# A change to a kernel

A Trainium2 kernel in raw Bass. Each change is traced through the code before it is run; then its result is given, and at the end why.

## The inputs

From the reference program:

~~~python
D_MODEL = 1024
BATCH = 1
SEQ = 256
DEPTH = 2
DEC_BATCH = 8
DEC_SEQ = 16
PAST_LEN = 256
CHUNK = 64
N_META = 16
HEAD_DIM = 64
N_HEADS_A = D_MODEL // (2 * HEAD_DIM)
N_HEADS_B = D_MODEL // (2 * HEAD_DIM)
N_KV_B = 2
GROUP_B = N_HEADS_B // N_KV_B
WINDOW = 128
WINDOW_CHUNKS = WINDOW // CHUNK
Q_BLOCK = 128
D_FF = 2816
N_EXPERTS = 8
TOP_K = 2
MOE_FF = 1408
EPS = 1e-6
NEG = -1e30
WIDTH_A = N_HEADS_A * HEAD_DIM
WIDTH_B = N_HEADS_B * HEAD_DIM
KV_WIDTH_B = N_KV_B * HEAD_DIM
OFF_QA = 0
OFF_KA = OFF_QA + WIDTH_A
OFF_VA = OFF_KA + WIDTH_A
OFF_FA = OFF_VA + WIDTH_A
OFF_QB = OFF_FA + N_HEADS_A
OFF_KB = OFF_QB + WIDTH_B
OFF_VB = OFF_KB + KV_WIDTH_B
IN_COLS = OFF_VB + KV_WIDTH_B
N_DENSE = (DEPTH + 1) // 2
N_MOE = DEPTH // 2
kernel_name = 'hybrid_fox_swa_stream_step'
_drawn_inputs = setup_inputs
def setup_inputs(seed: int = 0) -> dict:
    key = jax.random.key(seed)
    ks = jax.random.split(key, 28)
    f32 = jnp.float32
    def nrm(k, shape, scale=1.0):
        return jax.random.normal(k, shape, f32) * scale
    swa_rows = min(WINDOW, PAST_LEN)
    return {
        'x_prompt': nrm(ks[0], (BATCH, SEQ, D_MODEL)),
        'x_sample': nrm(ks[1], (DEC_BATCH, DEC_SEQ, D_MODEL)),
        'cache_fox_k': nrm(ks[2], (DEPTH, DEC_BATCH, PAST_LEN, N_HEADS_A, HEAD_DIM)),
        'cache_fox_v': nrm(ks[3], (DEPTH, DEC_BATCH, PAST_LEN, N_HEADS_A, HEAD_DIM)),
        'cache_fox_logf': jax.nn.log_sigmoid(2.0 + nrm(ks[4], (DEPTH, DEC_BATCH, PAST_LEN, N_HEADS_A))),
        'cache_swa_k': nrm(ks[5], (DEPTH, DEC_BATCH, swa_rows, N_KV_B, HEAD_DIM)),
        'cache_swa_v': nrm(ks[6], (DEPTH, DEC_BATCH, swa_rows, N_KV_B, HEAD_DIM)),
        'meta_tokens': nrm(ks[7], (N_META, D_MODEL)),
        'g_attn': 1.0 + nrm(ks[8], (DEPTH, D_MODEL), 0.05),
        'w_in': nrm(ks[9], (DEPTH, D_MODEL, IN_COLS), D_MODEL ** -0.5),
        'b_f': 2.0 + nrm(ks[10], (DEPTH, N_HEADS_A), 0.1),
        'qn_a': 1.0 + nrm(ks[11], (DEPTH, HEAD_DIM), 0.05),
        'kn_a': 1.0 + nrm(ks[12], (DEPTH, HEAD_DIM), 0.05),
        'qn_b': 1.0 + nrm(ks[13], (DEPTH, HEAD_DIM), 0.05),
        'kn_b': 1.0 + nrm(ks[14], (DEPTH, HEAD_DIM), 0.05),
        'sinks': nrm(ks[15], (DEPTH, N_HEADS_B)),
        'w_out': nrm(ks[16], (DEPTH, D_MODEL, D_MODEL), D_MODEL ** -0.5),
        'g_ffn': 1.0 + nrm(ks[17], (DEPTH, D_MODEL), 0.05),
        'w_gate': nrm(ks[18], (N_DENSE, D_MODEL, D_FF), D_MODEL ** -0.5),
        'w_up': nrm(ks[19], (N_DENSE, D_MODEL, D_FF), D_MODEL ** -0.5),
        'w_down': nrm(ks[20], (N_DENSE, D_FF, D_MODEL), D_FF ** -0.5),
        'w_router': nrm(ks[21], (N_MOE, D_MODEL, N_EXPERTS), D_MODEL ** -0.5),
        'b_router': nrm(ks[22], (N_MOE, N_EXPERTS), 0.01),
        'we_gate': nrm(ks[23], (N_MOE, N_EXPERTS, D_MODEL, MOE_FF), D_MODEL ** -0.5),
        'we_up': nrm(ks[24], (N_MOE, N_EXPERTS, D_MODEL, MOE_FF), D_MODEL ** -0.5),
        'we_down': nrm(ks[25], (N_MOE, N_EXPERTS, MOE_FF, D_MODEL), MOE_FF ** -0.5),
    }
def setup_inputs(seed=0):
    import zlib
    import numpy as np
    out = dict(_drawn_inputs(seed))
    spreads = {}
    factors = {'sinks': 2.748}
    for name, (base, spread) in spreads.items():
        noise = np.random.default_rng([zlib.crc32(name.encode()), seed]).standard_normal(out[name].shape)
        drawn = base * np.exp(spread * noise) if base else spread * noise
        out[name] = jnp.asarray(drawn.astype(out[name].dtype))
    for name, factor in factors.items():
        out[name] = (out[name] * factor).astype(out[name].dtype)
    return out
~~~

## The kernel

This version passes the check below. Parts that the changes do not touch are left out, as marked.

~~~python
from contextlib import ExitStack
import numpy as np
import concourse.bass as bass
from concourse import mybir
ALU = mybir.AluOpType
ACT = mybir.ActivationFunctionType
F32 = mybir.dt.float32
F32R = mybir.dt.float32r
U32 = mybir.dt.uint32
I32 = mybir.dt.int32
AX_X = mybir.AxisListType.X
P = 128
DEPTH = 2
D = 1024
KD = D // P
HD = 64
NMETA, SEQ = 16, 256
# ... lines 18 to 20 left out
T = TP + TSM
PAST = 256
CHUNK = 64
H = 8
# ... lines 25 to 27 left out
E = 8
MFF = 1408
MCH = MFF // P
MBLK = 4
MB = MFF // MBLK
# ... lines 33 to 40 left out
MD0 = 5
QT = [(0, NMETA), (NMETA, 128), (NMETA + 128, 128), (TP, TSM)]
TM = T - NMETA
# ... lines 44 to 50 stand in the diff
for _n, _w in (("g_attn", KD), ("g_ffn", KD), ("qn_a", 1), ("kn_a", 1), ("qn_b", 1), ("kn_b", 1), ("b_f", H),
               ("sink", 16), ("b_r", E)):
    PC[_n] = _o
    _o += _w
NPAR = _o
# ... lines 56 to 58 left out
def shape_tables():
    f = np.float32
    ident = np.eye(P, dtype=f)
# ... lines 62 to 96 left out
    first = np.broadcast_to((np.arange(E)[None, :] < np.arange(E)[:, None]).reshape(1, 64), (P, 64))
    tokid = (np.arange(NT) * P)[None, :] + p[:, None]
    parts = [("ident", ident), ("pm", pm), ("ones", np.ones((P, P))),
             ("mean", np.full((P, P), 1.0 / D)),
             ("negtri", negtri), ("newtri", newtri), ("cmask", cmask), ("mmask", mmask), ("smask", smask), ("dist", dist),
             ("negslope", negslope), ("bmask", bmask), ("tris", tri_strict), ("iota", iota), ("first", first),
# ... lines 103 to 114 left out
def unit_plan():
# ... lines 116 to 137 left out
    for n, u in enumerate(units):
# ... lines 139 to 145 left out
NCOL = NPAIR * 3 + 1
# ... lines 147 to 151 left out
SQ_PER_LAYER = 2 * KD + NCOL
LAG = 4
VCOL, VHALF = H * HD + P + H, (H * HD + P + H) // 2
VWID, DWID, MGW = 2 * VCOL, FCH // 2 * P, KD // 2 * MB
# ... lines 156 to 174 left out
def build(nc, xT, params, w_vf, w_col, w_o, w_gu, w_d, w_egu, w_ed0, w_ed1, w_r, ck_fox, cv_fox, clf,
          ck_swa, cv_swa, tables, o_kfox, o_vfox, o_lf, o_kswa, o_vswa, o_y):
    with ExitStack() as ctx:
        def sb(name, shape, dt=F32):
            return ctx.enter_context(nc.sbuf_tensor(name, shape, dt))
# ... lines 180 to 186 stand in the diff
        PARTS = 2 * KD * T
        AREA = 2 * FCH * T + PARTS
        area_at = nc.sbuf_base + (-nc.sbuf_base) % 64
        sb("area_fence", [P, AREA + 16])
        def place(name, o, shape, dt=F32):
            n = int(np.prod(shape[1:]))
            assert o + n <= AREA, (name, o + n)
            return nc.alloc_sbuf_tensor_at(name, shape, dt, offset=area_at + 4 * o), o + n
        hT = sb("hT", [P, KD, T])
        parts_at = [0, AREA - PARTS]
        aH = [place(f"aH{x}", o, [P, KD, T], F32R)[0] for x, o in enumerate(parts_at)]
        aL = [place(f"aL{x}", o + KD * T, [P, KD, T], F32R)[0] for x, o in enumerate(parts_at)]
# ... lines 199 to 201 left out
        raw = sb("raw", [P, RAW, PIECE])
        WH = sb("WH", [P, SPL, PIECE], F32R)
        WL = sb("WL", [P, SPL, PIECE], F32R)
        tab = sb("tab", [P, NTAB])
        nf_smp = sb("nf_smp", [P, 2, 384])
        par = sb("par", [P, NPAR])
        gq = sb("gq", [P, 2])
        nsink = sb("nsink", [P, 16])
        sq = sb("sq", [P, 2, T])
        rt = sb("rt", [P, 2, T])
        rs = sb("rs", [P, 2, T])
        sqsum = rt[:, 1, :]
        prob = sb("prob", [P, 4, 384])
        eps_ms = prob[:, :, :].rearrange("p n k -> p (n k)")[:, 4 * 384 - T:]
        probT = sb("probT", [P, 3, 384])
        small = sb("small", [P, 32])
        eps_col = sb("eps_col", [P, 1])
        lf = sb("lf", [P, 4, H])
        lz = sb("lz", [P, 4, H])
        le = sb("le", [P, 4, H])
        aT, _ = place("aT", 0, [P, KD, T])
        (qk, qbd, v_tok, vb_tok, NFp, NFs, clf_sb, lbd, kc, vc, ksw, vsw, nf_pmt, osm) = ([None] * DEPTH for _ in range(14))
        for l in range(DEPTH):
            _o = PARTS if l == 0 else 0
            qk[l], _o = place(f"qk{l}", _o, [P, NCOL, T])
            qbd[l], _o = place(f"qbd{l}", _o, [P, 8, 256])
            v_tok[l], _o = place(f"v_tok{l}", _o, [P, 4, 512])
            vb_tok[l], _o = place(f"vb_tok{l}", _o, [P, 4, P])
            NFp[l], _o = place(f"NFp{l}", _o, [P, TP])
            NFs[l], _o = place(f"NFs{l}", _o, [P, 384])
            clf_sb[l], _o = place(f"clf_sb{l}", _o, [P, 2, 64])
            lbd[l], _o = place(f"lbd{l}", _o, [P, 64])
            kc[l], _o = place(f"kc{l}", _o, [P, 2048])
            vc[l], _o = place(f"vc{l}", _o, [P, 2048])
            ksw[l], _o = place(f"ksw{l}", _o, [P, 1024])
            vsw[l], _o = place(f"vsw{l}", _o, [P, 1024])
            nf_pmt[l], _o = place(f"nf_pmt{l}", _o, [P, 2 * TP])
# ... lines 239 to 245 stand in the diff
        onehot, _o = place("onehot", _o, [P, 2, TM], F32R)
        cmp1, _o = place("cmp1", _o, [P, NT, 64])
        cmp2, _o = place("cmp2", _o, [P, NT, 64])
        _c = _o
        ctk, _ = place("ctk", _o, [P, NT, D])
        xTH, _o = place("xTH", _o, [P, KD, P], F32R)
        xTL, _o = place("xTL", _o, [P, KD, P], F32R)
        mTH, _o = place("mTH", _o, [P, MCH, P], F32R)
        mTL, _o = place("mTL", _o, [P, MCH, P], F32R)
        yo, _ = place("yo", _o, [P, NT, D])
        y12 = [place("y12_0", 0, [P, NT, D])[0], place("y12_1", _c, [P, NT, D])[0]]
        wr = sb("wr", [P, KD, E])
        lg = sb("lg", [P, NT, E])
        rank = sb("rank", [P, NT, E])
        gate = sb("gate", [P, NT, E])
        mem = sb("mem", [P, NT, E])
        rtc, rsc = sb("rtc", [P, 4, E]), sb("rsc", [P, 4, E])
        sel1 = sb("sel1", [P, NT, E])
        sel2 = sb("sel2", [P, NT, E])
        posm = sb("posm", [P, NT, E])
# ... lines 266 to 271 stand in the diff
        gidx = sb("gidx", [P, 1], U32)
        didx = sb("didx", [P, 1], U32)
        cnt = sb("cnt", [1, 8])
        cnt_i = sb("cnt_i", [1, 2], I32)
# ... lines 276 to 281 left out
        ident, pm, ones, mean = (table(x) for x in ("ident", "pm", "ones", "mean"))
# ... lines 283 to 290 left out
        first, tokid, tok2 = table("first"), table("tokid"), table("tok2")
        raw_full = [sem(f"raw_full{i}") for i in range(RAW)]
        moe_full = [sem(f"moe_full{i}") for i in range(MRAW)]
        hi_ready, lo_ready, piece_done = sem("hi_ready"), sem("lo_ready"), sem("piece_done")
        aH_ready, aL_ready, yH_ready = sem("aH_ready"), sem("aL_ready"), sem("yH_ready")
        htmp_ready, hH_ready = sem("htmp_ready"), sem("hH_ready")
        xTH_ready, xTL_ready, mTH_ready, mTL_ready = (sem(x) for x in ("xTH_ready", "xTL_ready", "mTH_ready", "mTL_ready"))
        x_loaded = [sem(f"x_loaded{k}") for k in range(KD)]
        tab0_loaded, tab_loaded = sem("tab0_loaded"), sem("tab_loaded")
        em_ready, sqe_ready, us_ready, gs_ready = sem("em_ready"), sem("sqe_ready"), sem("us_ready"), sem("gs_ready")
        act_passed, dve_passed, pool_passed = sem("act_passed"), sem("dve_passed"), sem("pool_passed")
# ... lines 302 to 308 stand in the diff
        sq_ready, sq_used, mean_done = sem("sq_ready"), sem("sq_used"), sem("mean_done")
        root_ready, recip_ready, a_ready = sem("root_ready"), sem("recip_ready"), sem("a_ready")
        za_ready, ze_ready, zl_ready, logf_ready = (sem(x) for x in ("za_ready", "ze_ready", "zl_ready", "logf_ready"))
# ... lines 312 to 321 left out
        h_added = sem("h_added")
# ... lines 323 to 326 left out
        ctT_done, ctk_stored = sem("ctT_done"), sem("ctk_stored")
# ... lines 328 to 331 left out
        gidx_ready, didx_ready, xg_loaded, xgT_done = (sem(x) for x in ("gidx_ready", "didx_ready", "xg_loaded", "xgT_done"))
        msilu_ready, mh_ready, mhT_done = sem("msilu_ready"), sem("mh_ready"), sem("mhT_done")
# ... lines 334 to 359 left out
        def split_high(p, it=None, per=0):
# ... lines 361 to 367 left out
            nc.scalar.activation(WH[:, p % SPL, 0:w], landing(p), ACT.Copy).then_inc(hi_ready, 1)
# ... lines 369 to 377 left out
        def _(sp):
# ... lines 379 to 444 left out
            def load_moe(src, m, it=None):
# ... lines 446 to 448 left out
                elif m >= RAW:
# ... lines 450 to 453 left out
            def load_expert(e, x, n):
                if x % MPER < 16:
                    src = w_egu[bass.ds(e * 16 + x % MPER, 1)].rearrange("o p n -> (o p) n")
                else:
                    m, hf = DOWN[x - 16]
                    src = (w_ed1 if hf else w_ed0)[bass.ds(e * 4 + m, 1)].rearrange("o p n -> (o p) n")
# ... lines 460 to 468 stand in the diff
                with sp.If(most > r * P):
                    with sp.Fori(0, E - 1) as e:
                        for x in range(MPRE, MPER):
# ... lines 472 to 483 left out
                                sp.dma_start(y12[hf][:, x, :], y_rows[hf][1 + 2 * P * x:1 + 2 * P * (x + 1), :].rearrange(
                                    "(t w) d -> t (w d)", w=2)).then_inc(y12_loaded[hf][x], 16)
        @block.gpsimd
# ... lines 487 to 493 stand in the diff
                    else:
                        pool.wait_ge(sq_used, i0 + k)
                        nc.gpsimd.tensor_tensor(sqsum, sqsum, sq[:, (i0 + k) % 2, :], ALU.add).then_inc(sq_used, 1)
            for l in range(DEPTH):
# ... lines 498 to 506 left out
                for i, (t0, r) in enumerate(QT):
                    pool.dma_start(o_vfox[l, t0:t0 + r, :], v_tok[l][0:r, i, :]).then_inc(out_done, 16)
                    pool.dma_start(o_vswa[l, t0:t0 + r, :], vb_tok[l][0:r, i, :]).then_inc(out_done, 16)
                pool.wait_ge(logf_ready, l + 1)
                for i, (t0, r) in enumerate(QT):
                    pool.dma_start(o_lf[l, t0:t0 + r, :], lf[0:r, i, :]).then_inc(out_done, 16)
                pool.wait_ge(qbd_zeroed, l + 1)
                def add_eps(x):
                    i = l * SQ_PER_LAYER + KD + x
                    pool.wait_ge(em_ready, l + 1)
                    pool.wait_ge(sq_ready, i + 1)
                    nc.gpsimd.tensor_tensor(sq[:, i % 2, :], sq[:, i % 2, :], eps_ms, ALU.add).then_inc(sqe_ready, 1)
                def finish(x):
# ... lines 520 to 528 left out
                    elif c < 8:
# ... lines 530 to 534 left out
                for x, c in enumerate(COLS):
# ... lines 536 to 544 left out
                for j, u in enumerate(BY_LAYER[l]):
# ... lines 546 to 552 left out
                    nc.gpsimd.tensor_scalar(prob[0:rows, n % 4, 0:keys], prob[0:rows, n % 4, 0:keys],
                                            small[0:rows, 12 + n % 4:13 + n % 4], None, ALU.mult).then_inc(norm_ready, 1)
                sum_squares(l, 1)
            def store_rows(e, n):
# ... lines 557 to 559 left out
                for hf in range(2):
                    pool.wait_ge(my_copied[hf], n + 1)
                    pool.sem_inc(pool_passed, 1)
                    nc.gpsimd.indirect_dma_start(
                        out=y_rows[hf][:, :], out_offset=bass.IndirectOffsetOnAxis(ap=didx[:, 0:1], axis=0),
                        in_=yev[:, 512 * hf:512 * hf + 512], in_offset=None, bounds_check=2 * TM, oob_is_err=False
                        ).then_inc(my_stored[hf], 16)
                for hf in range(2):
                    pool.wait_ge(my_stored[hf], n * 16 + 16)
# ... lines 569 to 575 stand in the diff
                pool.sem_inc(pool_passed, 1)
# ... lines 577 to 582 stand in the diff
            pool.wait_ge(cnt_ready, 1)
            most = pool.value_load(cnt_i[0:1, 0:1], min_val=0, max_val=T)
            with pool.Fori(0, MAXR) as r:
# ... lines 586 to 599 left out
        def _(pe):
            mm = nc.tensor.matmul
            def mm3(out, aw, bw, start, stop):
                mm(out, aw[0], bw[0], start=start, stop=False)
                mm(out, aw[0], bw[1], start=False, stop=False)
                return mm(out, aw[1], bw[0], start=False, stop=stop)
            def act_parts(x, k, t0=0, t1=T):
                return aH[x][:, k, t0:t1], aL[x][:, k, t0:t1]
# ... lines 608 to 611 left out
            def all_features(x, out, p, it=None, per=0, norm_i=None, t0=0):
                split(p, it, per)
                wh, wl = piece(p, KD)
                for k in range(KD):
                    if norm_i is not None:
                        act_split(norm_i, k)
                    last = mm3(out[:, t0:T], (wh[:, k, :], wl[:, k, :]), act_parts(x, k, t0), k == 0, k == KD - 1)
                last.then_inc(piece_done, 1)
            def norm(l, w):
                pe.wait_ge(sq_used, l * SQ_PER_LAYER + (KD + NCOL) * w + KD)
                mm(bank[6][:, 0:T], mean, sqsum, start=True, stop=True).then_inc(mean_done, 1)
            def logits(k):
                pe.wait_ge(a_ready, k + 1)
                for i, (t0, r) in enumerate(TT):
                    last = mm(bank[3 + i][:, 0:E], aT[:, k, t0:t0 + r], wr[:, k, :], start=(k == 0), stop=(k == KD - 1))
                return last
            def scores(u):
# ... lines 629 to 636 left out
                if u["what"] == "prompt":
                    h0, q0, k0 = 64 * u["h2"], u["q0"], u["k0"]
                    last = mm(S[0:rows, 0:keys], qk[l][h0:h0 + 64, qc, q0:q0 + rows], qk[l][h0:h0 + 64, kk, k0:k0 + keys],
                              start=True, stop=True)
                elif u["what"] == "meta":
                    for h2 in range(2):
                        h0 = 64 * h2
                        last = mm(S[32 * h2:32 * h2 + 32, 0:keys], qk[l][h0:h0 + 64, qc, 0:32], qk[l][h0:h0 + 64, kk, 0:keys],
# ... lines 645 to 712 left out
            for l in range(DEPTH):
                for i in range(4):
# ... lines 715 to 722 left out
                    for x, (t0, r) in enumerate(QT):
# ... lines 724 to 730 left out
                        if i == 3 and x == 0:
                            pe.wait_ge(sq_used, l * SQ_PER_LAYER + KD)
                            for y, (s0, _) in enumerate(QT):
                                col = mm(bank[0][:, 400 + E * y:400 + E * y + E], sqsum[:, s0:s0 + P], mean[:, 0:E], start=True, stop=True)
                            col.then_inc(mean_done, 1)
                    last.then_inc(piece_done, 1)
                def forget_sums():
# ... lines 738 to 748 left out
                    mm(bank[7][0:64, PAST:384], lbd[l][:, :], newtri, start=False, stop=True).then_inc(nf_done, 1)
                def head_mean(x):
# ... lines 751 to 756 left out
                    mm(bank[4 + x % 2][:, 0:T], pm, sq[:, i % 2, :], start=True, stop=True).then_inc(sq_used, 1)
# ... lines 758 to 775 left out
                for i in range(NU + LAG + 1):
                    if i == 0:
                        pe.wait_ge(nf_copied, 2 * (l + 1))
                    elif i == 1:
                        pe.wait_ge(col_done, l * NCOL + NCOL - 2)
                    elif i in (2, 3):
                        pe.wait_ge(colroot_ready, l * NCOL + NCOL - 3 + i)
                    elif i == LAG:
# ... lines 784 to 796 left out
                for m in range(KD):
                    if m >= 2:
                        pe.wait_ge(h_added, l * KD + m - 1)
                    all_features(l, bank[m % 2], AT["wo", l] + m, t0=0 if l < DEPTH - 1 else NMETA)
                    if m and l == DEPTH - 1:
                        logits(m - 1)
                if l % 2 == 0:
                    def chunk(c, it=None):
                        if c >= 2:
                            pe.wait_ge(us_ready, count(c - 1, it, CBODY))
                        for w in range(2):
                            if it is None and c == 0:
                                pe.wait_ge(h_added, (l + 1) * KD - 1 + w)
# ... lines 810 to 821 left out
                    for m in range(KD):
                        if m >= 4:
                            pe.wait_ge(h_added2, m - 3)
                        for hf in range(2):
# ... lines 826 to 828 left out
                            for c in range(FCH // 2):
                                o = (hf * (FCH // 2) + c) * T
                                last = mm3(bank[4 + m % 4][:, 0:T], (wh[:, c, :], wl[:, c, :]),
# ... lines 832 to 863 stand in the diff
                else:
                    pe.wait_ge(xg_loaded, n * 16 + 16)
                for k in range(4):
                    last = nc.tensor.transpose(bank[b][:, P * k:P * k + P], xg[:, P * (4 * hf + k):P * (4 * hf + k) + P], ident)
                last.then_inc(xgT_done, 1)
            def find_slots(n):
                for e in range(E):
                    pe.wait_ge(oneh_ready, n + (e + 1))
                    F = bank[5][:, 0:2] if e == 0 else bank[3][:, 2 * e:2 * e + 2]
                    for i in range(NT):
                        last = mm(F, onehot[:, e % 2, P * i:P * i + P], slot_of[:, i, e, :], start=(i == 0), stop=(i == NT - 1))
# ... lines 875 to 880 left out
            with pe.Fori(0, MAXR) as r:
                with pe.If(most > r * P):
                    with pe.Fori(0, E) as e:
                        n = r * E + e
                        def hidden_T(j):
                            pe.wait_ge(mh_ready, n * 4 + (j + 1))
                            if j in (1, 2):
                                pe.wait_ge(mTL_ready, n * 4 + j)
                            for x, c in enumerate(groups[j]):
                                last = nc.tensor.transpose(bank[0 if j == 3 else 4][:, P * x:P * x + P], mh[:, P * c:P * c + P], ident)
# ... lines 891 to 903 left out
                        pe.wait_ge(xTL_ready, n * 2 + 2)
                        for j in range(MBLK):
                            if j >= 2:
                                pe.wait_ge(mh_ready, n * 4 + (j - 1))
                            for w in range(2):
                                for hf in range(2):
# ... lines 910 to 912 left out
                                    for k in range(KD // 2):
                                        kk = hf * (KD // 2) + k
                                        last = mm3(bank[2 * (j % 2) + w][:, 0:MB], (xTH[:, kk, :], xTL[:, kk, :]),
# ... lines 916 to 943 left out
        def _(act):
            A = nc.scalar.activation
            def square(i, src):
                if i >= 2:
                    act.wait_ge(sq_used, i - 1)
                A(sq[:, i % 2, :], src, ACT.Square).then_inc(sq_ready, 1)
            def norm_square(l, w, k):
                if w:
                    act.wait_ge(h_added, l * KD + k + 1)
# ... lines 953 to 955 left out
            def part_high(i, k):
                g0 = PC["g_ffn" if i % 2 else "g_attn"]
                A(aH[(i + 1) // 2][:, k, :], hT[:, k, :], ACT.Copy, scale=par[:, g0 + k:g0 + k + 1]).then_inc(aH_ready, 1)
# ... lines 959 to 966 left out
            for l in range(DEPTH):
# ... lines 968 to 970 left out
                act.wait_ge(mean_done, 1 + 2 * l if l == 0 else 4)
                A(rtc[:, :, :].rearrange("p t e -> p (t e)"), bank[0][:, 400:400 + 4 * E], ACT.Sqrt, bias=eps_col[:, 0:1]
                  ).then_inc(root_ready, 1)
                act.wait_ge(recip_ready, 2 * l + 1)
                act.wait_ge(piece_done, v + 4)
                for i, (t0, r) in enumerate(QT):
                    A(v_tok[l][0:r, i, 0:VHALF], bank[i][0:r, 0:VHALF], ACT.Copy, scale=rsc[0:r, i, 0:1]).then_inc(va_copied, 1)
                split_high(v + 3 + SPL)
                act.wait_ge(za_ready, l + 1)
                A(le[:, :, :], le[:, :, :], ACT.Exp, scale=-1.0).then_inc(ze_ready, 1)
                act.wait_ge(ze_ready, l + 1)
                A(le[:, :, :], le[:, :, :], ACT.Ln, bias=1.0).then_inc(zl_ready, 1)
                def head_root(x):
                    act.wait_ge(sq_used, l * SQ_PER_LAYER + KD + x + 1)
                    if x >= 2:
                        act.wait_ge(colrecip_ready, l * NCOL + x - 1)
                    A(rt[:, x % 2, :], bank[4 + x % 2][:, 0:T], ACT.Sqrt).then_inc(colroot_ready, 1)
# ... lines 988 to 1003 left out
                def copy_T(u):
# ... lines 1005 to 1011 left out
                    else:
                        w = -(-keys // P) * P
                        last = A(probT[:, n % 3, 0:w], PT[:, 0:w], ACT.Copy)
                    last.then_inc(probT_copied, 1)
                def copy_samples(g):
                    act.wait_ge(av_done, last_sample_of_g[g] + 1)
                    A(osm[l][:, :], bank[1][:, 0:256], ACT.Copy).then_inc(osm_copied, 1)
                def take_samples(g):
                    act.wait_ge(osT_done, g + 1)
                    smp = bank[1][:, 256:512].rearrange("p (b h q) -> p b h q", b=BS, h=2)
                    for h2 in range(2):
                        last = A(aH[l][64 * h2:64 * h2 + 64, pair_tile(g), TP:T].rearrange("p (b q) -> p b q", b=BS),
                                 smp[64 * h2:64 * h2 + 64, :, h2, :], ACT.Copy)
                    last.then_inc(sH_ready, 1)
                def take_prompt(g):
                    act.wait_ge(av_done, last_of_g[g] + 1)
                    t0 = 0 if l < DEPTH - 1 else NMETA
                    A(aH[l][:, pair_tile(g), t0:TP], bank[0][:, t0:TP], ACT.Copy).then_inc(yH_ready, 1)
# ... lines 1030 to 1042 left out
                if l == DEPTH - 1:
                    A(rtc[:, 0, 0:1], eps_col[:, 0:1], ACT.Sqrt)
# ... lines 1045 to 1050 left out
                if l % 2 == 0:
                    act.wait_ge(mean_done, 3)
                    A(rt[:, 0, :], bank[6][:, 0:T], ACT.Sqrt, bias=eps_col[:, 0:1]).then_inc(root_ready, 1)
                    def chunk(c, it=None):
# ... lines 1055 to 1057 left out
                        A(sq[:, c % 2, :], sq[:, c % 2, :], ACT.Silu).then_inc(silu_ready, 1)
# ... lines 1059 to 1066 left out
                    for m in range(KD):
                        for hf in range(2):
                            split_high(AT["down"] + 2 * m + hf + SPL)
                        norm_square(l + 1, 0, m)
                        if m == 0:
                            act.wait_ge(par_loaded, 16 * (l + 2))
# ... lines 1073 to 1084 stand in the diff
                act.wait_ge(xgT_done, n * 2 + (hf + 1))
                A(xTH[:, 4 * hf:4 * hf + 4, :].rearrange("p k t -> p (k t)"), bank[b][:, :], ACT.Copy).then_inc(xTH_ready, 1)
            act.wait_ge(cnt_ready, 1)
# ... lines 1088 to 1090 left out
            with act.Fori(0, MAXR) as r:
                with act.If(most > r * P):
                    with act.Fori(0, E) as e:
                        n = r * E + e
                        M = AT["moe"] + SPL
                        def copy_hidden(j):
                            act.wait_ge(mhT_done, n * 4 + (j + 1))
                            c0, w = groups[j][0], len(groups[j])
                            A(mTH[:, c0:c0 + w, :].rearrange("p c t -> p (c t)"), bank[0 if j == 3 else 4][:, 0:P * w],
                              ACT.Copy).then_inc(mTH_ready, 1)
                        for j in range(MBLK):
# ... lines 1102 to 1110 stand in the diff
                                copy_hidden(j - 1)
                        with act.If(e < E - 1):
                            copy_tokens(n + 1, 0)
# ... lines 1114 to 1123 left out
                        A(yev[:, 0:512], bank[5][:, :], ACT.Copy).then_inc(my_copied[0], 1)
# ... lines 1125 to 1138 left out
        def _(dve):
            V = nc.vector
            nc.vector.memset(eps_col[:, 0:1], EPS).then_inc(eps_ready, 1)
            nc.vector.memset(lz[:, :, :], 0.0).then_inc(lz_zeroed, 1)
            nc.vector.memset(lg[:, :, :], 0.0).then_inc(lz_zeroed, 1)
            def part_low(i, k):
                g0 = PC["g_ffn" if i % 2 else "g_attn"]
                dve.wait_ge(aH_ready, i * KD + k + 1)
                V.scalar_tensor_tensor(aL[(i + 1) // 2][:, k, :], hT[:, k, :], par[:, g0 + k:g0 + k + 1],
                                       aH[(i + 1) // 2][:, k, :].bitcast(F32), ALU.mult, ALU.subtract).then_inc(aL_ready, 1)
# ... lines 1149 to 1154 left out
            for l in range(DEPTH):
                for x, nm in enumerate(("qn_a", "qn_b")):
                    V.tensor_scalar(gq[:, x:x + 1], par[:, PC[nm]:PC[nm] + 1], HD ** -0.5, None, ALU.mult)
                V.tensor_scalar(nsink[:, :], par[:, PC["sink"]:PC["sink"] + 16], -1.0, None, ALU.mult).then_inc(gains_ready, 1)
# ... lines 1159 to 1164 left out
                dve.wait_ge(root_ready, 2 * l + 1)
                V.reciprocal(rsc[:, :, :], rtc[:, :, :]).then_inc(recip_ready, 1)
# ... lines 1167 to 1169 left out
                for i, (t0, r) in enumerate(QT):
# ... lines 1171 to 1174 left out
                    V.tensor_scalar(vb_tok[l][0:r, i, :], bank[4 + i][0:r, rest:rest + P], by, None, ALU.mult).then_inc(vb_copied, 1)
                split_low(v + 3 + SPL)
                dve.wait_ge(vb_copied, 4 * (l + 1))
                V.scalar_tensor_tensor(le[:, :, :], lz[:, :, :], -1.0, lz[:, :, :], ALU.mult, ALU.max).then_inc(za_ready, 1)
# ... lines 1179 to 1181 left out
                V.tensor_tensor(lbd[l][:, :].rearrange("p (j b h) -> p j b h", j=NPAIR, b=BS),
                                bmask.rearrange("p (j b h) -> p j b h", j=NPAIR, b=BS),
                                lf[:, 3, :].rearrange("p (j h) -> p j h", j=NPAIR).unsqueeze(2).to_broadcast([P, NPAIR, BS, 2]),
                                ALU.mult).then_inc(lbd_ready, 1)
                def column(x):
                    if x + 1 < NCOL:
                        split_low(AT["col", l] + x + 1 + SPL)
                    if x < 0:
                        dve.wait_ge(mean_done, 2 if l == 0 else 5)
                        V.tensor_scalar(eps_ms, bank[6][:, 0:T], EPS, EPS * EPS, ALU.mult, ALU.add).then_inc(em_ready, 1)
# ... lines 1192 to 1199 left out
                    V.scalar_tensor_tensor(qk[l][:, c, :], bank[x % 4][:, 0:T], g, rs[:, x % 2, :],
                                           ALU.mult, ALU.mult).then_inc(col_done, 1)
# ... lines 1202 to 1210 left out
                def add_bias(u):
# ... lines 1212 to 1228 left out
                    else:
                        col = 2 if u["what"] == "meta" else 3 if u["what"] == "sample" else u["h2"]
                        V.scalar_tensor_tensor(S[0:rows, 0:keys], dist[0:rows, u["d0"]:u["d0"] + keys],
                                               negslope[0:rows, u["pr"], col:col + 1], S[0:rows, 0:keys],
                                               ALU.mult, ALU.add).then_inc(biased, 1)
# ... lines 1234 to 1278 left out
                def take_prompt(g):
                    dve.wait_ge(yH_ready, g + 1)
                    t0 = 0 if l < DEPTH - 1 else NMETA
# ... lines 1282 to 1308 left out
                for m in range(KD):
                    p = AT["wo", l] + m
                    dve.wait_ge(piece_done, p + 1)
                    t0 = 0 if l < DEPTH - 1 else NMETA
                    V.tensor_tensor(hT[:, m, t0:T], hT[:, m, t0:T], bank[m % 2][:, t0:T], ALU.add).then_inc(h_added, 1)
                    if l == DEPTH - 1:
                        dve.wait_ge(h_added, l * KD + m + 1)
                        V.tensor_scalar(aT[:, m, t0:T], hT[:, m, t0:T], par[:, PC["g_ffn"] + m:PC["g_ffn"] + m + 1], None,
                                        ALU.mult).then_inc(a_ready, 1)
# ... lines 1318 to 1321 left out
                if l % 2 == 0:
                    part_low(2 * l + 1, KD - 1)
                    dve.wait_ge(out_done, 16 * OUTS_PER_LAYER * (l + 1))
                    dve.wait_ge(root_ready, 2 * l + 2)
                    V.reciprocal(rs[:, 0, :], rt[:, 0, :]).then_inc(recip_ready, 1)
                    dve.wait_ge(recip_ready, 2 * l + 2)
                    def chunk(c, it=None):
# ... lines 1329 to 1331 left out
                        V.tensor_tensor(sq[:, c % 2, :], bank[2 * (c % 2)][:, 0:T], rs[:, 0, :], ALU.mult).then_inc(gs_ready, 1)
                        dve.wait_ge(piece_done, count(p + 2, it, 2 * CBODY))
                        up = rt[:, c % 2, :]
                        V.tensor_tensor(up, bank[2 * (c % 2) + 1][:, 0:T], rs[:, 0, :], ALU.mult).then_inc(us_ready, 1)
# ... lines 1336 to 1343 left out
                        V.tensor_tensor(high, sq[:, c % 2, :], up, ALU.mult).then_inc(hH_ready, 1)
                        V.tensor_tensor(up, sq[:, c % 2, :], up, ALU.mult).then_inc(htmp_ready, 1)
# ... lines 1346 to 1368 left out
                steps[0] += 1
                ins.then_inc(route, 1)
                dve.wait_ge(route, steps[0])
# ... lines 1372 to 1378 stand in the diff
            for i in range(NT):
                V.scalar_tensor_tensor(lg[:, i, :], bank[3 + i][:, 0:E], rsc[:, i, 0:1], br, ALU.mult, ALU.add).then_inc(route, 1)
            steps[0] = NT
# ... lines 1382 to 1388 left out
            step(V.tensor_tensor(cmp2[:, :, :], cmp2[:, :, :], first.unsqueeze(1).to_broadcast([P, NT, 64]), ALU.mult))
# ... lines 1390 to 1393 left out
            step(V.tensor_scalar(posm[:, :, :], mem[:, :, :], -1e6, 1e6, ALU.mult, ALU.add))
# ... lines 1395 to 1404 left out
            def find_slots(n, nth, after_first=None):
# ... lines 1406 to 1425 left out
                V.tensor_scalar(empty[:, 0:1], bank[5][:, 1:2], 0.5, float(OOB), ALU.is_lt, ALU.mult)
                V.tensor_scalar(empty[:, 1:E], found[:, :, 1], 0.5, float(OOB), ALU.is_lt, ALU.mult).then_inc(empty_ready, 1)
# ... lines 1428 to 1437 left out
            step(V.tensor_tensor(gate[:, :, :], gate[:, :, :], mem[:, :, :], ALU.mult))
            step(V.tensor_reduce(rden[:, 0:NT], gate[:, :, :], AX_X, ALU.add))
            step(V.reciprocal(rden[:, 4:4 + NT], rden[:, 0:NT]))
            step(V.tensor_tensor(gate[:, :, :], gate[:, :, :], rden[:, 4:4 + NT].unsqueeze(2).to_broadcast([P, NT, E]), ALU.mult))
            for w, sel in enumerate((sel1, sel2)):
                step(V.tensor_tensor(tmp8[:, :, :], gate[:, :, :], sel[:, :, :], ALU.mult))
# ... lines 1444 to 1449 stand in the diff
            dve.wait_ge(cnt_ready, 1)
            most = dve.value_load(cnt_i[0:1, 0:1], min_val=0, max_val=T)
            copy_tokens(0, 0)
            copy_tokens(0, 1, 4)
            with dve.Fori(0, MAXR) as r:
                with dve.If(most > r * P):
                    with dve.Fori(0, E) as e:
# ... lines 1457 to 1463 left out
                                            ALU.subtract).then_inc(mTL_ready, 1)
                        for j in range(MBLK):
                            for x in range(3):
# ... lines 1467 to 1474 stand in the diff
                        with dve.If(e < E - 1):
                            copy_tokens(n + 1, 0)
                        with dve.Else():
# ... lines 1478 to 1498 left out
            for hf in range(2):
                for x in range(NT):
# ... lines 1501 to 1503 left out
                    V.scalar_tensor_tensor(out, y[:, x, 0:512], gcol[:, x:x + 1], bank[YB[x][hf]][:, :],
                                           ALU.mult, ALU.add).then_inc(y_half, 1)
                    dve.wait_ge(y_half, NT * hf + x + 1)
                    V.scalar_tensor_tensor(out, y[:, x, 512:1024], gcol[:, NT + x:NT + x + 1], out,
                                           ALU.mult, ALU.add).then_inc(y_ready, 1)
def kernel(**inputs):
# ... lines 1510 to 1515 left out
    A = H * HD
    tok = np.concatenate([x["meta_tokens"], x["x_prompt"][0], x["x_sample"].reshape(TSM, D)], axis=0)
# ... lines 1518 to 1520 left out
    for l in range(DEPTH):
        w = x["w_in"][l]
        q_a, k_a, v_a, f_a, q_b, k_b, v_b = np.split(w, [A, 2 * A, 3 * A, 3 * A + H, 4 * A + H, 4 * A + H + P], axis=1)
# ... lines 1524 to 1529 left out
        rows = np.concatenate([np.arange(A)] + [A + pc for pc in pair_cols])
# ... lines 1531 to 1585 left out
~~~

## The check

Each version is built for the chip and then run in the instruction-level simulator with its race detector on. The run must end, and the outputs must be finite and agree with the reference within bounds. A version can fail by a data race, a semaphore race, a deadlock, NaN or inf, wrong values, a read of memory that it has not written, or a refusal by the build. The simulator fills memory that was never written with NaN and refuses most reads of bytes that still belong to an earlier tile. The race detector takes semaphore waits and drains, with what follows from them, as order. Queue order serves between TensorE's matmuls and transposes, except in the row-tile case below; on another engine it does not order a compute instruction's write after an earlier compute instruction's read, whatever the distance. It also counts as data races, when nothing orders them, two engines on one PSUM bank and 32-partition quadrant, reads included; two matmuls from different row tiles of one tiling mode into one bank and quadrant; and two Pool instructions in which different Q7 cores both read or both write the same 16 partitions, the cores being counted from each operand's start partition. A wait on an engine's compute instruction covers its earlier compute instructions. Most reads of SBUF or PSUM bytes last written under another tensor's name are refused, padding included.

## Change 1, to the kernel above

~~~diff
--- before.py
+++ after.py
@@ -44,7 +44,8 @@
 NT = TM // P
 TT = [(NMETA + P * i, P) for i in range(NT)]
 YB = [(0, 1), (2, 3), (4, 7)]
-RB = [(6, 7), (0, 1), (6, 7)]
+RB = [(7, 1), (6, 0), (7, 1)]
+SUMB = [2, 6, 0]
 MAXR = NT
 PC = {}
 _o = 0
@@ -180,7 +181,7 @@
         def sem(name):
             return ctx.enter_context(nc.semaphore(name))
         bank = [ctx.enter_context(nc.psum_tensor(f"bank{i}", [P, 512], F32)) for i in range(8)]
-        c_rows = nc.dram_tensor("c_rows", [TM, D], F32).ap()
+        c_rows = nc.dram_tensor("c_rows", [TM, D + E], F32).ap()
         nf_rows = nc.dram_tensor("nf_rows", [DEPTH, H, TP], F32).ap()
         nf_seqs = nc.dram_tensor("nf_seqs", [DEPTH, BS * H, 384], F32).ap()
         y_rows = [nc.dram_tensor(f"y_rows{hf}", [2 * TM + 1, D // 2], F32).ap() for hf in range(2)]
@@ -239,7 +240,7 @@
             osm[l], _o = place(f"osm{l}", _o, [P, 256])
         hidH, _o = place("hidH", 0, [P, FCH * T], F32R)
         hidL, _o = place("hidL", _o, [P, FCH * T], F32R)
-        xg, _o = place("xg", KD * T, [P, D])
+        xg, _o = place("xg", KD * T, [P, D + E])
         sg, _o = place("sg", _o, [P, 2, MB])
         mh, _o = place("mh", _o, [P, MFF])
         yev, _o = place("yev", _o, [P, D])
@@ -266,6 +267,7 @@
         tmp8 = sb("tmp8", [P, NT, E])
         rden = sb("rden", [P, 8])
         gcol = sb("gcol", [P, 8])
+        rcol = sb("rcol", [P, 1])
         slot_of = sb("slot_of", [P, NT, E, 2], F32R)
         empty = sb("empty", [P, E])
         slot_tok = sb("slot_tok", [P, 2 * E], U32)
@@ -302,7 +304,7 @@
         tab2_loaded, eps_ready, lz_zeroed = sem("tab2_loaded"), sem("eps_ready"), sem("lz_zeroed")
         kc_loaded, vc_loaded, clf_loaded = sem("kc_loaded"), sem("vc_loaded"), sem("clf_loaded")
         va_copied, vb_copied, pe_in, pe_exp = sem("va_copied"), sem("vb_copied"), sem("pe_in"), sem("pe_exp")
-        ctk_copied = sem("ctk_copied")
+        ctk_copied, rsc_stored, rcol_ready = sem("ctk_copied"), sem("rsc_stored"), sem("rcol_ready")
         par_loaded = sem("par_loaded")
         swc_loaded = sem("swc_loaded")
         gains_ready = sem("gains_ready")
@@ -460,9 +462,6 @@
                 load_moe(src, x, n)
             for x in range(MPRE):
                 load_moe(w_egu[x], x)
-            for i, (t0, r) in enumerate(TT):
-                sp.wait_ge(ctk_copied, 2 * i + 2)
-                sp.dma_start(c_rows[P * i:P * i + P, :], ctk[0:r, i, :]).then_inc(ctk_stored, 16)
             sp.wait_ge(cnt_ready, 1)
             most = sp.value_load(cnt_i[0:1, 0:1], min_val=0, max_val=T)
             with sp.Fori(0, MAXR) as r:
@@ -487,7 +486,7 @@
         def _(pool):
             def sum_squares(l, w):
                 i0 = l * SQ_PER_LAYER + (KD + NCOL) * w
-                for k in range(1, KD):
+                for k in range(1, KD - (l == DEPTH - 1 and w)):
                     pool.wait_ge(sq_ready, i0 + k + 1)
                     if k == 1:
                         nc.gpsimd.tensor_tensor(sqsum, sq[:, i0 % 2, :], sq[:, (i0 + 1) % 2, :], ALU.add).then_inc(sq_used, 2)
@@ -569,7 +568,7 @@
                     pool.sem_inc(pool_passed, 1)
             def gather(e, n):
                 if not isinstance(e, int):
-                    pool.wait_ge(xgT_done, n * 2)
+                    pool.wait_ge(xTL_ready, n * 2)
                     pool.sem_inc(pool_passed, 1)
                 nc.gpsimd.tensor_copy(gidx[:, 0:1], slot_tok[:, bass.ds(e, 1)]).then_inc(gidx_ready, 1)
                 pool.wait_ge(gidx_ready, n + 1)
@@ -577,6 +576,7 @@
                 nc.gpsimd.indirect_dma_start(
                     out=xg[:, :], out_offset=None, in_=c_rows[:, :],
                     in_offset=bass.IndirectOffsetOnAxis(ap=gidx[:, 0:1], axis=0)).then_inc(xg_loaded, 16)
+            pool.wait_ge(rsc_stored, 16)
             pool.wait_ge(ctk_stored, 16 * NT)
             pool.wait_ge(sidx_ready, 1)
             gather(0, 0)
@@ -832,32 +832,41 @@
                                            (hidH[:, o:o + T], hidL[:, o:o + T]),
                                            hf + c == 0, hf == 1 and c == FCH // 2 - 1)
                             last.then_inc(piece_done, 1)
+            def mean_of(part, first):
+                for i, (t0, r) in enumerate(TT):
+                    last = mm(bank[SUMB[i]][:, 0:E], part[:, t0:t0 + r], mean[:, 0:E], start=first, stop=not first)
+                return last
+            def rows_of(i, hf):
+                t0, r = TT[i]
+                if i == 0 and hf:
+                    pe.wait_ge(h_added, DEPTH * KD)
+                elif i == 1:
+                    pe.wait_ge(root_ready, 2 * DEPTH + NT - 1)
+                elif i == 2:
+                    pe.wait_ge(ctk_copied, hf + 1)
+                for k in range(4):
+                    last = nc.tensor.transpose(bank[RB[i][hf]][:, P * k:P * k + P], aT[:, 4 * hf + k, t0:t0 + r], ident)
+                last.then_inc(ctT_done, 1)
+            pe.wait_ge(sq_used, DEPTH * SQ_PER_LAYER - 1)
+            pe.wait_ge(h_added, DEPTH * KD - 1)
+            mean_of(sqsum, True)
             logits(KD - 1).then_inc(logits_done, 1)
-            pe.wait_ge(sq_used, DEPTH * SQ_PER_LAYER)
-            for i, (t0, r) in enumerate(TT):
-                last = mm(bank[2][:, E * i:E * i + E], sqsum[:, t0:t0 + r], mean[:, 0:E], start=True, stop=True)
-            last.then_inc(mean_done, 1)
-            def rows_of(i):
-                t0, r = TT[i]
-                for hf in range(2):
-                    if i == 1:
-                        pe.wait_ge(h_added, DEPTH * KD - 1 + hf)
-                    elif i == 2:
-                        pe.wait_ge(ctk_copied, hf + 1)
-                    for k in range(4):
-                        last = nc.tensor.transpose(bank[RB[i][hf]][:, P * k:P * k + P], aT[:, 4 * hf + k, t0:t0 + r], ident)
-                    last.then_inc(ctT_done, 1)
-            rows_of(0)
-            rows_of(1)
+            pe.wait_ge(sq_ready, DEPTH * SQ_PER_LAYER)
+            mean_of(sq[:, (DEPTH * SQ_PER_LAYER - 1) % 2, :], False).then_inc(mean_done, 1)
+            for hf in range(2):
+                rows_of(0, hf)
+            for hf in range(2):
+                rows_of(1, hf)
+            rows_of(2, 0)
             pe.wait_ge(memv_ready, 1)
             for i in range(NT):
                 for j in range(i + 1):
                     last = mm(bank[2][:, 64 + E * i:64 + E * i + E], tris if i == j else ones, mem[:, j, :], start=(j == 0), stop=(j == i))
             last.then_inc(pos_done, 1)
+            rows_of(2, 1)
             for i in range(NT):
                 last = mm(bank[3][0:1, 0:E], ones[:, 0:1], mem[:, i, :], start=(i == 0), stop=(i == NT - 1))
             last.then_inc(pos_done, 1)
-            rows_of(2)
             def tokens_T(n, hf, b=7):
                 if hf and b == 7:
                     pe.wait_ge(xTL_ready, n * 2 + 1)
@@ -1073,12 +1082,25 @@
                         part_high(2 * l + 2, m)
             act.wait_ge(out_done, 16 * DEPTH * OUTS_PER_LAYER)
             act.wait_ge(mean_done, 6)
-            A(rtc[:, 0:NT, :].rearrange("p t e -> p (t e)"), bank[2][:, 0:NT * E], ACT.Sqrt, bias=eps_col[:, 0:1]).then_inc(root_ready, 1)
+            for i in range(NT):
+                A(rtc[:, i, :], bank[SUMB[i]][:, 0:E], ACT.Sqrt, bias=eps_col[:, 0:1]).then_inc(root_ready, 1)
+            def rows_copy(i, hf):
+                act.wait_ge(ctT_done, 2 * i + hf + 1)
+                A(ctk[:, i, 512 * hf:512 * hf + 512], bank[RB[i][hf]][:, :], ACT.Copy).then_inc(ctk_copied, 1)
+            def rows_store(i):
+                act.wait_ge(ctk_copied, 2 * i + 2)
+                act.dma_start(c_rows[P * i:P * i + P, 0:D], ctk[:, i, :]).then_inc(ctk_stored, 16)
+            rows_copy(0, 0)
+            rows_copy(0, 1)
+            rows_copy(1, 0)
+            rows_store(0)
             act.wait_ge(recip_ready, 2 * DEPTH)
-            for i in range(NT):
-                for hf in range(2):
-                    act.wait_ge(ctT_done, 2 * i + hf + 1)
-                    A(ctk[:, i, 512 * hf:512 * hf + 512], bank[RB[i][hf]][:, :], ACT.Copy, scale=rsc[:, i, 0:1]).then_inc(ctk_copied, 1)
+            act.dma_start(c_rows[:, D:D + E].rearrange("(t p) e -> p t e", p=P), rsc[:, 0:NT, :]).then_inc(rsc_stored, 16)
+            rows_copy(1, 1)
+            rows_copy(2, 0)
+            rows_store(1)
+            rows_copy(2, 1)
+            rows_store(2)
             act.wait_ge(pe_in, 1)
             A(gate[:, :, :], tmp8[:, :, :], ACT.Exp).then_inc(pe_exp, 1)
             def copy_tokens(n, hf, b=7):
@@ -1102,9 +1124,11 @@
                             split_high(M + 4 * j, n, MPER)
                             split_high(M + 4 * j + 1, n, MPER)
                             act.wait_ge(piece_done, count(AT["moe"] + 4 * j + 2, n, MPER))
+                            if j == 0:
+                                act.wait_ge(rcol_ready, n + 1)
                             if j >= 2:
                                 act.wait_ge(mh_ready, n * 4 + (j - 1))
-                            A(sg[:, j % 2, :], bank[2 * (j % 2)][:, 0:MB], ACT.Silu).then_inc(msilu_ready, 1)
+                            A(sg[:, j % 2, :], bank[2 * (j % 2)][:, 0:MB], ACT.Silu, scale=rcol[:, 0:1]).then_inc(msilu_ready, 1)
                             split_high(M + 4 * j + 2, n, MPER)
                             split_high(M + 4 * j + 3, n, MPER)
                             if j:
@@ -1372,7 +1396,7 @@
             def b4(ap, shape):
                 return ap.to_broadcast(shape)
             br = par[:, PC["b_r"]:PC["b_r"] + E]
-            dve.wait_ge(root_ready, 2 * DEPTH)
+            dve.wait_ge(root_ready, 2 * DEPTH + NT - 1)
             V.reciprocal(rsc[:, 0:NT, :], rtc[:, 0:NT, :]).then_inc(recip_ready, 1)
             dve.wait_ge(recip_ready, 2 * DEPTH)
             dve.wait_ge(logits_done, 1)
@@ -1444,6 +1468,10 @@
                 step(V.tensor_reduce(gcol[:, NT * w:NT * w + NT], tmp8[:, :, :], AX_X, ALU.add))
             def copy_tokens(n, hf, b=7):
                 dve.wait_ge(xTH_ready, n * 2 + (hf + 1))
+                if hf == 0:
+                    if not isinstance(n, int):
+                        dve.wait_ge(mh_ready, n * 4)
+                    V.tensor_copy(rcol[:, 0:1], xg[:, D:D + 1]).then_inc(rcol_ready, 1)
                 V.tensor_tensor(xTL[:, 4 * hf:4 * hf + 4, :].rearrange("p k t -> p (k t)"), bank[b][:, :],
                                 xTH[:, 4 * hf:4 * hf + 4, :].bitcast(F32).rearrange("p k t -> p (k t)"),
                                 ALU.subtract).then_inc(xTL_ready, 1)
@@ -1467,8 +1495,10 @@
                                 split_low(M + 4 * j + x, n, MPER)
                             dve.wait_ge(msilu_ready, n * 4 + (j + 1))
                             dve.wait_ge(piece_done, count(AT["moe"] + 4 * j + 4, n, MPER))
-                            V.tensor_tensor(mh[:, MB * j:MB * j + MB], sg[:, j % 2, :], bank[2 * (j % 2) + 1][:, 0:MB],
-                                            ALU.mult).then_inc(mh_ready, 1)
+                            if j == 0:
+                                dve.wait_ge(rcol_ready, n + 1)
+                            V.scalar_tensor_tensor(mh[:, MB * j:MB * j + MB], bank[2 * (j % 2) + 1][:, 0:MB], rcol[:, 0:1],
+                                                   sg[:, j % 2, :], ALU.mult, ALU.mult).then_inc(mh_ready, 1)
                             split_low(M + 4 * j + 3, n, MPER)
                             if j:
                                 copy_hidden(j - 1)
~~~

### Trace

1. The diff, in order:
- `RB` becomes (7,1),(6,0),(7,1); `SUMB = [2, 6, 0]` is new.
- `c_rows` is [TM, D+E]; `xg` grows by 8 words, shifting later area tiles.
- `rcol` [P,1] is new, as are semaphores `rsc_stored` and `rcol_ready`.
- SP loses its three `c_rows` stores.
- Pool's last sum of squares stops at k=6.
- `gather` in the expert loop waits on `xTL_ready`, and the first one on `rsc_stored`.
- PE: sums in two parts, rows by halves, counts interleaved.
- ACT: three Sqrt, unscaled row copies, its own stores, Silu scaled by `rcol`.
- DVE: root wait of 6, `rcol` copy, `scalar_tensor_tensor` for `mh`.

2. Space. T=400, TM=384, NT=3, FCH=22, so AREA = 17600+6400 = 24000 words. `xg` 3200..4232, `sg` to 4936, `mh` to 6344, `yev` to 7368, `onehot` to 8136, `cmp1`/`cmp2` to 8520. `ctk` is 8520..11592; `xTH` also starts at 8520, `xTL` ends 10568, `mTH` 11976, `mTL` 13384, `yo` 16456. All fit below both 24000 and `aH1` at 17600. The shift is 32 bytes, so element alignment holds. `aT` and `y12_0` end at or before 3200, clear of `xg`. Layer 1 tiles beneath are `qk` 0..5200, `qbd` to 7248, `v_tok` to 9296, and so on. No tile edge moved across one of these boundaries.

3. Pool count. For l=1, w=1, i0 = 2S-8 with S = SQ_PER_LAYER. k=1 adds 2 and k=2..6 add 5, giving `sq_used` = 2S-1. PE waits `DEPTH * SQ_PER_LAYER - 1`, which is exact, so `sqsum` holds k=0..6. The last square has index 2S-1, buffer 1. ACT's `square` waits `sq_used` ≥ 2S-2, reached when Pool finished k=5, the last Pool read of buffer 1. Pool at k=6 reads buffer 0. PE waits `sq_ready` ≥ 2S and reads buffer 1. The sum is complete, with no overlap.

4. Do the sum banks still have readers? Banks 2, 6, 0 are written after `h_added` ≥ 15. Bank 0's last user was m=6, and the DVE add of m=6 is the 15th increment. Bank 1 (m=7) is not touched here. Bank 6 was last read in layer 1 for `eps_ms` as far as the printed lines show, before `em_ready`, which Pool awaited before raising later `sq_used`. The uses of banks 2 and 6 in attention are partly left out, but the output projection follows attention.

5. Accumulation. The first `mean_of` has start=True in three separate banks with M=128, so all quadrants are cleared and then set. Between the parts, PE writes only banks 3, 4, 5 in `logits(7)`. The second part has start=False and adds where the bits are set. The Trainium skill on PSUM gives that rule. No other group opens in banks 2, 6 or 0 meanwhile.

6. `mean_done`: layer 0 gives 1, 2, 3, layer 1 gives 4, 5, and this gives 6; ACT waits 6. `root_ready`: layer 0 gives 1, 2, layer 1 gives 3, and the three Sqrt give 4, 5, 6. The waits of `2 * DEPTH + NT - 1` are 6 on PE and DVE. `recip_ready` then becomes 4, matching `2 * DEPTH`.

7. Row banks. `rows_of(0,0)` writes bank 7 while ACT may read 2, 6, 0: disjoint. `rows_of(0,1)` writes bank 1 after `h_added` 16, when DVE has read m=7. `rows_of(1,*)` writes 6 and 0, whose sums ACT has read by `root_ready` 6. `rows_of(2,0)` reuses bank 7 after `ctk_copied` 1, and `rows_of(2,1)` bank 1 after 2. ACT copies in order (0,0),(0,1),(1,0),(1,1),(2,0),(2,1) with `ctT_done` 1..6, the order PE raises them. DVE reads 3, 4, 5 and PE counts in 2 and 3, none of them a row bank. The count into bank 2 follows `memv_ready`, which follows DVE's root wait and so ACT's read. The bank 3 count also follows it.

8. Can PE and ACT block each other? ACT's (1,0) copy needs ctT 3, which needs root 6, already issued by ACT. ACT then waits `recip_ready` 4, which needs only root 6. (2,1) needs PE past `memv_ready`. The DVE lines up to that increment are partly left out; the old PE order likewise put `memv_ready` ahead of all of `rows_of(2)`, so ACT's `pe_in` turn already came after it. PE's wait for `sq_used` precedes `logits(7)`, but Pool's k=6 needs only ACT's square of m=6.

9. DRAM. ACT stores columns 0:D of each 128-row block after `ctk_copied` 2i+2, and columns D:D+E from `rsc` after `recip_ready` 4. The destination `(t p) e -> p t e` has shape [128,3,8], as does `rsc[:, 0:NT, :]`. Row t*128+p matches token block t. `rsc` is written in all 8 columns by the three Sqrt of width 8 and the reciprocal. Pool waits `rsc_stored` 16 and `ctk_stored` 48, the full totals, so sharing one semaphore among three DMAs leaves no early pass. The DMA page's warning concerns waits below the total. `xTH` overlays `ctk`, but its write follows `xg_loaded`, hence the stores.

10. Did SP rely on the removed `ctk_copied` waits? The loads of x < MPRE stood before them. Later loads come after `cnt_ready`; the slot waits are left out. The final `y12` loads concern rows stored by experts, which transitively follow the gather. Nothing printed loses its order.

11. Gather reuse. Gather n in the expert loop waits `xTL_ready` ≥ 2n. That DVE increment follows `xTH_ready`, hence both `xgT_done` of n-1. It also comes after the `rcol` copy of n-1 on DVE, and the wait covers earlier instructions of that engine. Thus both readers of `xg` finish first. For n=1 the value is 2, raised by the two calls before the loop; for n=7 it is 14, seven pairs.

12. `rcol` read. DVE waits `xTH_ready` 2n+1, from `xgT_done` 2n+1, from PE's `xg_loaded` 16n+16. Column D was therefore filled by the same gather, under the name `xg`. The row fetch is 1032 words, the width of both sides.

13. `rcol` overwrite. The copy for n+1 waits `mh_ready` 4(n+1). In the body DVE has already issued all four `mh` of n, so the self-wait ends. `mh` j=3 waited `msilu_ready` 4n+4, so ACT's four scaled reads are finished as well. Could n=0 miss its wait? It is a Python int with no previous reader. Readers at j=0 wait `rcol_ready` n+1: 1 at n=0, 8 at n=7. Only DVE raises it, once per expert step; the Else branch for e=7 is partly left out.

14. Values. Rows now carry h·g unnormalised. The gate product is silu(r·G) and the hidden value is U·r·silu(r·G), with r per slot on the partition. Slots are partitions of both `bank` and `rcol`, so the factor lines up. Router logits still use `rsc`. Hi/lo splitting is relative and unaffected by the scale.

15. Legality. `scalar_tensor_tensor` has one PSUM input, one SBUF input and an SBUF [P,1] scalar, all from partition 0. The ScalarE page allows a [128,1] scale operand. ACT may issue plain DMAs, and no cast occurs. Two semaphores are added; the total is left out, but growth is small.

16. No fault was found. The riskiest access is the gather's overwrite of `xg` beside the new `rcol` read, closed by `pool.wait_ge(xTL_ready, n * 2)`. Next is the reuse of banks 6 and 0, closed by the `root_ready` wait. What remains uncertain lies in unprinted loop waits and the Else branch. The forecast is a pass.

Verdict before the run: it passes the check (chance of passing: 87 in 100).

### Result

The version passed the check. It also gave the right result on a Trainium2 chip.

## Why change 1 passed

A near version failed with a data race:

~~~text
RaceCondition: Single-core race (core 0)
WRITE(rcol) without proper synchronization with prior op READ(rcol) which is DVE instruction #967, but this WRITE is only synchronized with DVE instructions through #964.
[cut]
~~~

From that version to this one:

~~~diff
--- before.py
+++ after.py
@@ -1470,4 +1470,6 @@
                 dve.wait_ge(xTH_ready, n * 2 + (hf + 1))
                 if hf == 0:
+                    if not isinstance(n, int):
+                        dve.wait_ge(mh_ready, n * 4)
                     V.tensor_copy(rcol[:, 0:1], xg[:, D:D + 1]).then_inc(rcol_ready, 1)
                 V.tensor_tensor(xTL[:, 4 * hf:4 * hf + 4, :].rearrange("p k t -> p (k t)"), bank[b][:, :],
~~~

The easiest place to break is the single column `rcol`. In an expert step DVE reads it in four `V.scalar_tensor_tensor(mh...)` instructions. In the same trip DVE then overwrites it for the next expert in `copy_tokens(n + 1, 0)`, through `V.tensor_copy(rcol[:, 0:1], xg[:, D:D + 1])`.

Program order on DVE does not order a write after an earlier read; the check states this, and the message applies it. What orders them is `dve.wait_ge(mh_ready, n * 4)`. Called with n+1, it waits for 4(n+1), which the j=3 product of step n raises. That product had waited for `msilu_ready` at 4n+4, so the four ACT reads through `scale=rcol[:, 0:1]` are finished too.

The near version lacks exactly this wait. Its run reports a WRITE of `rcol` against a READ by DVE instruction #967, with synchronization only through #964. The message does not name the source lines; the read is likely the j=3 `mh` product. The first call, with n=0 as a Python int, skips the wait and has no earlier reader.

The chip result was right for this version. The near version on a chip is not run.

The trace in hindsight. The forecast was right. Step 13 decided it: the copy for n+1 waits for `mh_ready` 4(n+1), which covers the four DVE reads and, through `msilu_ready` 4n+4, the four ACT reads. Step 16 ranked the `xg` overwrite as riskiest, while the near run broke at the `rcol` write that step 13 had closed.

Step 4's "Bank 6 was last read in layer 1 for `eps_ms`" rests on left-out attention lines, as does its bank 2 remark. Steps 8, 10 and 13 lean on unprinted DVE lines, slot waits and the Else branch. The pass shows that the checker reports nothing there.

To carry over. When a change adds a one-slot per-trip scalar that the same DVE queue reads and later overwrites, look for a completion wait covering the last read before the overwrite, and check that it also covers readers on other engines.
